# A change to a kernel

A Trainium2 kernel in raw Bass for eight cores. Each change is traced through the code before it is run; then its result is given, and at the end why.

## The inputs

From the reference program:

~~~python
D_MODEL = 2048
BATCH = 8
SEQ = 2048
DEPTH = 2
HEAD_DIM = 128
MIX_HEADS = D_MODEL // HEAD_DIM
MLA_HEADS = MIX_HEADS // 2
NSA_HEADS = MIX_HEADS // 4
MOBA_HEADS = MIX_HEADS - MLA_HEADS - NSA_HEADS
MIX_WIDTH = (MLA_HEADS + NSA_HEADS + MOBA_HEADS) * HEAD_DIM
ROPE_THETA = 500000.0
PARTIAL_ROT = HEAD_DIM // 4
QBLK = 128
MLA_Q_RANK = 512
MLA_KV_RANK = 512
MLA_NOPE = 128
MLA_ROPE = 64
MLA_V = HEAD_DIM
NSA_CMP_LEN = 32
NSA_CMP_STRIDE = 16
NSA_CMP_HIDDEN = HEAD_DIM
NSA_SEL_LEN = 64
NSA_SEL_TOPK = 16
NSA_WINDOW = 512
NSA_FORCE_SCORE = 1.0e4
MOBA_BLOCK = 256
MOBA_TOPK = 3
MOBA_QCHUNK = 64
MEM_LEN = 256
MEM_HEADS = 4
D_FF = 4 * D_MODEL
DEEPNORM_ALPHA = (2 * DEPTH) ** 0.25
DEEPNORM_BETA = (8 * DEPTH) ** -0.25
IN_WIDTH = sum(IN_SPLITS)
kernel_name = 'hybrid_mla_nsa_moba_deepnorm'
def setup_inputs(seed: int = 0) -> dict:
    key = jax.random.key(seed)
    ks = jax.random.split(key, 24)
    L, D = DEPTH, D_MODEL
    f32 = jnp.float32
    def w(k, shape, fan_in, scale=1.0):
        return jax.random.normal(k, shape, f32) * (scale * fan_in ** -0.5)
    def gain(k, shape):
        return 1.0 + 0.02 * jax.random.normal(k, shape, f32)
    def bias(k, shape):
        return 0.02 * jax.random.normal(k, shape, f32)
    return {
        'x': jax.random.normal(ks[0], (BATCH, SEQ, D), f32),
        'mem': jax.random.normal(ks[1], (BATCH, MEM_LEN, D), f32),
        'ln_in_g': gain(ks[2], (D,)),
        'ln_in_b': bias(ks[3], (D,)),
        'w_in': w(ks[4], (L, D, IN_WIDTH), D),
        'mla_q_norm': gain(ks[5], (L, MLA_Q_RANK)),
        'mla_kv_norm': gain(ks[6], (L, MLA_KV_RANK)),
        'mla_w_uq': w(ks[7], (L, MLA_Q_RANK, MLA_HEADS * (MLA_NOPE + MLA_ROPE)), MLA_Q_RANK),
        'mla_w_ukv': w(ks[8], (L, MLA_KV_RANK, MLA_HEADS * (MLA_NOPE + MLA_V)), MLA_KV_RANK),
        'nsa_cmp_w1': w(ks[9], (L, 2, NSA_CMP_LEN * HEAD_DIM, NSA_CMP_HIDDEN), NSA_CMP_LEN * HEAD_DIM),
        'nsa_cmp_w2': w(ks[10], (L, 2, NSA_CMP_HIDDEN, HEAD_DIM), NSA_CMP_HIDDEN),
        'nsa_cmp_pos': 0.1 * jax.random.normal(ks[11], (L, 2, NSA_CMP_LEN, HEAD_DIM), f32),
        'w_out': w(ks[12], (L, MIX_WIDTH, D), MIX_WIDTH, DEEPNORM_BETA),
        'ln1_g': gain(ks[13], (L, D)),
        'ln1_b': bias(ks[14], (L, D)),
        'mem_wq': w(ks[15], (L, D, D), D),
        'mem_wkv': w(ks[16], (L, D, 2 * D), D),
        'mem_wo': w(ks[17], (L, D, D), D, DEEPNORM_BETA),
        'ln2_g': gain(ks[18], (L, D)),
        'ln2_b': bias(ks[19], (L, D)),
        'mlp_w1': w(ks[20], (L, D, D_FF), D),
        'mlp_w2': w(ks[21], (L, D_FF, D), D_FF, DEEPNORM_BETA),
        'ln3_g': gain(ks[22], (L, D)),
        'ln3_b': bias(ks[23], (L, D)),
    }
~~~

## The kernel

This version passes the check below. Parts that the changes do not touch are left out, as marked.

~~~python
import ml_dtypes
import numpy as np
import concourse.bass as bass
import concourse.mybir as mybir
from concourse.bass_utils import run_bass_kernel_spmd
F32 = mybir.dt.float32
BF16 = mybir.dt.bfloat16
AF = mybir.ActivationFunctionType
ALU = mybir.AluOpType
AX = mybir.AxisListType
D = 2048
S_ = 2048
NT = 16
# ... lines 14 to 20 left out
class Tk:
    __slots__ = ("w", "r", "excl", "dead")
    def __init__(self, inherit=None):
        self.w = ()
        self.r = dict(inherit) if inherit else {}
        self.excl = False
        self.dead = None
# ... lines 28 to 30 left out
        self.tks = tks
        self.tk = tks[0]
    def __getitem__(self, k):
        return self.h[k]
class Sched:
    def __init__(self, nc):
# ... lines 37 to 44 left out
        self.dsem = {q: [[self._sem(), 0] for _ in range(n)] for q, n in (("sp", 16), ("pool", 16), ("act", 16))}
        self.drr = {q: 0 for q in self.dsem}
        self.total = 0
    def _sem(self):
        self.nsem += 1
        return self.nc.semaphore(f"sm{self.nsem}").__enter__()
# ... lines 51 to 102 left out
    def op(self, eng, fn, reads=(), writes=()):
        todo = self._waits(eng, self._gather(eng, reads, writes, False))
        for tok in todo[:-1]:
            self.e[eng].wait_ge(tok[0], tok[1])
        if todo and eng == "pool":
            self.e[eng].wait_ge(todo[-1][0], todo[-1][1])
        ins = fn(self.e[eng])
        if todo and eng != "pool":
            ins._wait_ge(todo[-1][0], todo[-1][1])
        if self.pcnt[eng] >= 30000:
            self.psem[eng] = self._sem()
            self.pcnt[eng] = 0
        self.pcnt[eng] += 1
        if eng == "pe":
            self.total += 1
        sem = self.psem[eng]
        ins.then_inc(sem, 1)
        tok = (sem, self.pcnt[eng], eng, self._snapshot(eng))
        for t in reads:
            t.r[eng] = tok
        for t in writes:
            t.w = (tok,)
            t.r = {}
        return tok
    def dma(self, q, out, in_, reads=(), writes=(), **kw):
        toks = self._gather(q, reads, writes, True)
        lst = self.dsem[q]
        i = self.drr[q]
        self.drr[q] = (i + 1) % len(lst)
        ent = lst[i]
        if ent[1] > 0:
            toks.append((ent[0], 16 * ent[1], "dma", None))
        for tok in self._waits(q, toks):
            self.e[q].wait_ge(tok[0], tok[1])
        ent[1] += 1
        self.e[q].dma_start(out=out, in_=in_, **kw).then_inc(ent[0], 16)
        tok = (ent[0], 16 * ent[1], "dma", self._snapshot(q))
        for t in reads:
            t.r[("d", ent[0].num)] = tok
        for t in writes:
            t.w = (tok,)
            t.r = {}
        return tok
# ... lines 146 to 162 left out
class Arena:
# ... lines 164 to 167 left out
    def alloc(self, name, shape, dt, at, nsub=1, adopt=None, view=None):
        nb = 4 if dt == F32 else 2
        for s in shape[1:]:
            nb *= s
        lo, hi = at, at + nb
        assert at % 32 == 0 and hi <= SB_SIZE, (name, at, hi)
        inh = {}
        keep = []
        for rec in self.recs:
            rlo, rhi, tks, rname = rec
            if rhi <= lo or rlo >= hi:
                keep.append(rec)
                continue
            for tk in tks:
                if tk.dead is None:
                    tk.dead = f"{rname} overwritten by {name}"
                _merge(inh, tk)
            if rlo < lo or rhi > hi:
                keep.append(rec)
        self.n += 1
        h = view
        if h is None:
            h = self.nc.alloc_sbuf_tensor_at(f"b{self.n}_{name}", list(shape), dt, offset=SB_BASE + at, align_bytes=32)
        tks = [Tk(inh) for _ in range(nsub)]
        if adopt is not None:
            for i, tk in enumerate(tks):
                w = {}
                for src in adopt(i):
                    for tok in src.w:
                        if tok[0].num not in w or w[tok[0].num][1] < tok[1]:
                            w[tok[0].num] = tok
                tk.w = tuple(w.values())
        keep.append((lo, hi, tks, name))
        self.recs = keep
        return Buf(h, tks)
class Rot:
    def __init__(self, bufs):
        self.bufs = bufs
        self.i = 0
    def next(self):
        b = self.bufs[self.i]
        self.i = (self.i + 1) % len(self.bufs)
        return b
# ... lines 211 to 244 left out
def make_consts():
# ... lines 246 to 291 left out
    nb = np.arange(8)
# ... lines 293 to 320 left out
W_SPECS = [("wi_" + n, [DEPTH, 128, 16, SLAB_N[n]]) for n, _ in IN_SLABS] + [
# ... lines 322 to 328 left out
def lay_out(inp):
# ... lines 330 to 356 left out
    for n in ("ln_in_g", "ln_in_b", "ln1_g", "ln1_b", "ln2_g", "ln2_b", "ln3_g", "ln3_b"):
        w[n] = c(inp[n])
    return w
A_H = 0
A_S1 = 65536
A_S2 = 81920
A_KR = 98304
A_NQ = 102400
A_KS = 118784
A_KW = 122880
A_VS = 126976
A_VW = 131104
A_NSM = 135232
A_MQ = 136704
A_MK = 153088
# ... lines 372 to 378 stand in the diff
    A = Arena(nc)
    def din(name, shape, dt=F32):
        return nc.dram_tensor(name, list(shape), dt, kind="ExternalInput").ap()
    def dscr(name, shape, dt):
        return nc.dram_tensor(name, list(shape), dt, kind="Internal").ap()
    x_d = din("x", [S_, D])
    mem_d = din("mem", [256, D])
    W = {n: din(n, s) for n, s in W_SPECS}
    C = {n: din(n, s, dt) for n, s, dt in CONST_SPECS}
    out_d = nc.dram_tensor("out", [S_, D], F32, kind="ExternalOutput").ap()
    hres = [dscr(f"hres{i}", [S_, D], F32) for i in range(3)]
    hres_tk = [[Tk() for _ in range(NT)] for _ in range(3)]
    memt_d = dscr("memt", [128, 2, 16, 128], BF16)
    memt_tk = Tk()
# ... lines 393 to 402 left out
    PS = nc.psum_tensor("ps", [128, 4096], F32).__enter__()
    PB = PS[:, :].bitcast(BF16)
    bank = [Tk() for _ in range(8)]
# ... lines 406 to 408 left out
    def nb(n):
        p = (bpos[0] + n - 1) // n * n % 6
        bpos[0] = (p + n) % 6
        return p
    def bk(i, a=0, b=512):
        return PS[:, i * 512 + a:i * 512 + b]
    def bkb(i, a=0, b=1024):
        return PB[:, i * 1024 + a:i * 1024 + b]
    ca = [A_C]
    def cbuf(name, shape, dt):
        nbytes = (4 if dt == F32 else 2)
        for s in shape[1:]:
            nbytes *= s
        b = A.alloc(name, shape, dt, ca[0])
        ca[0] += (nbytes + 31) // 32 * 32
        return b
    ident = cbuf("ident", [128, 128], BF16)
    tri = cbuf("tri", [128, 128], BF16)
    anti = cbuf("anti", [128, 128], BF16)
    p64 = cbuf("p64", [128, 128], BF16)
    p32 = cbuf("p32", [32, 32], BF16)
    small = cbuf("small", [128, 96], F32)
    small_tk = [Tk() for _ in range(96)]
    small_i = [0]
    accs = Rot([cbuf(f"acc{i}", [128, 128], F32) for i in range(3)])
    ones = cbuf("ones", [128, 128], BF16)
    epsc = cbuf("epsc", [128, 1], F32)
    qg = cbuf("qg", [128, 4], F32)
    kvg = cbuf("kvg", [128, 4], F32)
    cm0 = cbuf("cm0", [128, 256], BF16)
    S.op("dve", lambda e: e.memset(ones[:, :], 1.0), writes=[ones.tk])
# ... lines 440 to 445 stand in the diff
            i = 0
        small_i[0] = i + n
        return small[:, i:i + n], small_tk[i:i + n]
    def mm(out, lhsT, rhs, start, stop, reads, writes):
        tok = S.op("pe", lambda e: e.matmul(out, lhsT, rhs, start=start, stop=stop, skip_group_check=True),
                   reads=reads, writes=writes)
        if casts and S.total >= casts[0][0]:
            k = Tk()
            k.w = (tok,)
            casts.pop(0)[1](k)
# ... lines 456 to 459 left out
    def w2_cast(l, i, after=()):
# ... lines 461 to 465 left out
    def tp(out, in_, reads, writes):
        return S.op("pe", lambda e: e.transpose(out, in_, ident[:, :]), reads=list(reads) + [ident.tk], writes=writes)
    def act(out, in_, func, reads, writes, **kw):
        return S.op("act", lambda e: e.activation(out, in_, func, **kw), reads=reads, writes=writes)
    def cp(eng, out, in_, reads, writes):
        if eng == "act":
            return act(out, in_, AF.Copy, reads, writes)
        return S.op(eng, lambda e: e.tensor_copy(out, in_), reads=reads, writes=writes)
    def tt(out, a, b, op, reads, writes, eng="dve"):
# ... lines 475 to 478 left out
    def stt(out, a, s, b, op0, op1, reads, writes, **kw):
        return S.op("dve", lambda e: e.scalar_tensor_tensor(out=out, in0=a, scalar=s, in1=b, op0=op0, op1=op1, **kw),
                    reads=reads, writes=writes)
# ... lines 482 to 489 left out
    class Slots:
# ... lines 491 to 494 left out
        def at(self, when, fn):
            self.n += 1
            self.q.append((when, self.n, fn))
            self.q.sort(key=lambda e: e[:2])
# ... lines 499 to 502 left out
        def flush(self):
            while self.q:
                self.q.pop(0)[2]()
        def until(self, cond):
            while not cond():
                self.q.pop(0)[2]()
    slots = Slots()
    class LN:
        def __init__(self, g_ap, b_ap, g_at, b_at, hb_ats, dst, dst_tk, hT, evac, space, trbank, spread=False):
            self.g = A.alloc("ln_g", [128, D], F32, g_at)
            self.b = A.alloc("ln_b", [128, D], F32, b_at)
            if spread:
                for v, ap in ((self.g, g_ap), (self.b, b_ap)):
                    S.op("pool", lambda e: e.memset(v[:, :], 0.0), writes=[v.tk])
                    S.dma("sp", v[0:128:32, :], ap.partition_broadcast(4), writes=[v.tk])
            else:
                S.dma("sp", self.g[:, :], g_ap.partition_broadcast(128), writes=[self.g.tk])
# ... lines 520 to 525 stand in the diff
            tok = S.op("dve", lambda e: e.memset(self.acc[:, :], 0.0), reads=[], writes=[self.acc.tk])
# ... lines 527 to 535 stand in the diff
        def square(self, t, y, hf):
            sq, sqk = self.part(t, 4 + hf)
            act(self.junk[:, :], y[:, hf * 1024:(hf + 1) * 1024], AF.Square, [y.tk, sqk], [self.junk.tk, sqk], accum_out=sq)
        def norm(self, t, y, st):
            a0 = t * 8
            s12, sk = sm(2)
            S.op("dve", lambda e: e.tensor_reduce(out=s12, in_=self.acc[:, a0:a0 + 8].rearrange("p (a b) -> p a b", a=2),
                                                  axis=AX.X, op=ALU.add), reads=self.acck[a0:a0 + 8], writes=sk)
            ts(s12, s12, 1.0 / D, None, ALU.mult, None, sk, sk)
            mean = s12[:, 0:1]
            q, qk = sm()
            stt(q, mean, mean, epsc[:, 0:1], ALU.mult, ALU.subtract, sk + [epsc.tk], qk)
            sd, sdk = sm()
            act(sd, q, AF.Sqrt, qk + sk, sdk, scale=-1.0, bias=s12[:, 1:2])
            st["sd"] = (sd, sdk)
            stt(y[:, :], y[:, :], mean, self.g[:, :], ALU.subtract, ALU.mult, [y.tk, self.g.tk] + sk, [y.tk])
        def norm2(self, t, y, st):
            sd, sdk = st["sd"]
            rstd, rk = sm()
            S.op("dve", lambda e: e.reciprocal(rstd, sd), reads=sdk, writes=rk)
            stt(y[:, :], y[:, :], rstd, self.b[:, :], ALU.mult, ALU.add, [y.tk, self.b.tk] + rk, [y.tk])
            dk = [self.dst_tk[t]] if self.dst_tk is not None else []
            S.dma("sp", self.dst[t * 128:(t + 1) * 128, :], y[:, :], reads=[y.tk], writes=dk)
            if self.hT is None:
                st["free"] = True
        def cast(self, t, y, st):
# ... lines 562 to 567 stand in the diff
                tp(bkb(p + j // 8, (j % 8) * 128, (j % 8 + 1) * 128), st["hb"][:, j * 128:(j + 1) * 128],
                   [st["hb"].tk], [bank[p + j // 8]])
            for g2 in range(2):
                if callable(self.hT):
                    o, otk = self.hT(t, g2)
                else:
                    o, otk = self.hT[:, g2 * 8:(g2 + 1) * 8, t * 128:(t + 1) * 128], self.hT.tks[t]
                cp(self.evac, o, bkb(p + g2).rearrange("p (j q) -> p j q", j=8), [bank[p + g2]], [otk])
            st["done"] = True
        def go(self, t, y, after=None):
            st = {"free": False, "done": False}
            w = max(slots.now + 1500, self.next)
            self.next = w + self.space
            slots.at(w, lambda: self.norm(t, y, st))
            slots.at(w + 3000, lambda: self.norm2(t, y, st))
            if self.hT is not None:
# ... lines 584 to 590 stand in the diff
    trot = Rot([4, 6])
    def load_in(l, n, at, after=()):
        b = A.alloc("wi" + n, [128, 16, SLAB_N[n]], BF16, at)
        S.dma("pool", b[:, :, :], W["wi_" + n][l], reads=list(after), writes=[b.tk])
        return b
    def rope(raw, raw_tk, out, out_tk, pb, pb_tk, R, tab, pm, prb, t1, t2):
        mm(PS[0:R, prb * 512:prb * 512 + 512], pm[0:R, 0:R], raw, True, True, [pm.tk, raw_tk], [bank[prb]])
        tt(t1[0:R, :], pb, tab[0:R, 0, :], ALU.mult, [pb_tk, tab.tk], [t1.tk])
        tt(t2[0:R, :], PS[0:R, prb * 512:prb * 512 + 512], tab[0:R, 1, :], ALU.mult, [bank[prb], tab.tk], [t2.tk])
        tt(out, t1[0:R, :], t2[0:R, :], ALU.add, [t1.tk, t2.tk], [out_tk])
    def in_proj(l, hT, wA, wB, ln_in=None):
        T_ = {}
# ... lines 603 to 673 left out
        def compress():
# ... lines 675 to 692 left out
            def part(i):
                src = srcs[i]
                a = mrot.next()
                for ll in range(32):
                    rhs = src[:, ll, 0:127] if ll < 16 else src[:, ll - 16, 1:128]
                    mm(bk(a, 0, 127), cw[i][:, ll, :], rhs, ll == 0, ll == 31, [cw[i].tk, src.tk], [bank[a]])
                b = mrot.next()
                for ll in range(32):
                    mm(bk(b, 0, 1), cw[i][:, ll, :], pos[i][:, ll:ll + 1], ll == 0, ll == 31, [cw[i].tk, pos[i].tk], [bank[b]])
                cc, cck = sm()
                cp("dve", cc, bk(b, 0, 1), [bank[b]], cck)
                X, U = xg[:, 0:127], ug[:, 0:127]
                ts(X, bk(a, 0, 127), cc, None, ALU.add, None, [bank[a]] + cck, [xg.tk])
                tt(U, X, X, ALU.mult, [xg.tk], [ug.tk])
                ts(U, U, 0.0713548162726, 1.5957691216057308, ALU.mult, ALU.add, [ug.tk], [ug.tk])
                tt(U, U, X, ALU.mult, [ug.tk, xg.tk], [ug.tk])
                act(U, U, AF.Sigmoid, [ug.tk], [ug.tk])
                tt(hid[:, 0:127], U, X, ALU.mult, [ug.tk, xg.tk], [hid.tk])
                def fin():
                    o = mrot.next()
                    if i == 0:
                        mm(bk(o, 0, 127), cw2[0][:, :], hid[:, 0:127], True, True, [cw2[0].tk, hid.tk], [bank[o]])
                        cp("dve", kcT[:, 0:127], bk(o, 0, 127), [bank[o]], [kcT.tk])
                    else:
                        mm(PS[0:127, o * 512:o * 512 + 128], hid[:, 0:127], cw2[1][:, :], True, True,
                           [cw2[1].tk, hid.tk], [bank[o]])
                        cp("dve", vca[0:127, 0:128], PS[0:127, o * 512:o * 512 + 128], [bank[o]], [vca.tk])
                return fin
# ... lines 721 to 737 left out
        wG = load_in(l, "G", A_S1)
        tabs = Rot([A.alloc("rtab", [128, 2, 512], F32, A_S0 + 4096 * i) for i in range(2)])
# ... lines 740 to 744 left out
        wH = load_in(l, "H", A_S2)
        mk = A.alloc("mk", [128, 4, S_], BF16, A_MK, nsub=16)
        mks = lambda h: (lambda cs: mk[:, h, cs])
        feat(wG, [(h * 128, mks(h), (lambda c, h=h: mk.tks[h * 4 + c]), True) for h in range(4)], 32, "rope32", p32, tabs)
        flush_pend()
        wI = load_in(l, "I", A_S0)
# ... lines 751 to 759 stand in the diff
            ts(kmf[:, :], kmf[:, :], 1.0 / 256, None, ALU.mult, None, [kmf.tk], [kmf.tk])
            cp("dve", kmh[:, :], kmf[:, :], [kmf.tk], [kmh.tk])
            tt(kmf[:, :], kmf[:, :], kmh[:, :], ALU.subtract, [kmf.tk, kmh.tk], [kmf.tk])
            cp("dve", kml[:, :], kmf[:, :], [kmf.tk], [kml.tk])
        def rms_job(w, g, dst):
            acc = accs.next()
            acck = [Tk() for _ in range(16)]
            tok = S.op("dve", lambda e: e.memset(acc[:, :], 0.0), writes=[acc.tk])
# ... lines 768 to 771 left out
            for t in range(NT):
                b = mrot.next()
                mm16(b, 512, lambda kt: hT[:, kt, t * 128:(t + 1) * 128], lambda kt: w[:, kt, :], [hT.tks[t], w.tk])
# ... lines 775 to 777 left out
                sd, sdk = sm()
                act(sd, ss, AF.Sqrt, [acck[t]], sdk)
                r, rk = sm()
# ... lines 781 to 807 left out
        T_.update(mv=mv, vsw=vsw, gate=gate, ks=ks, kw=kw, nq=nq, kr=kr, kcT=kcT, vca=vca, mq=mq, mk=mk, cq=cq,
                  ckv=ckv, kmh=kmh, kml=kml)
# ... lines 810 to 812 left out
        st = []
# ... lines 814 to 865 left out
    def dense_block(j, ents, k_ap, k_tk, q_ap, q_tk, v_ap, v_tk, scale, final, extra=None, paired=None):
        out = []
        st_ = {"o": None, "first": True}
# ... lines 869 to 874 left out
        for si, e in enumerate(ents):
# ... lines 876 to 879 left out
            def Sf(d, entries=entries):
# ... lines 881 to 891 left out
                xs = [a for a in add if a[3] == d]
# ... lines 893 to 930 left out
    def plain_final(kt, j, ons, evac):
        def final(o, later):
            rv, rk = sm(2)
# ... lines 934 to 952 left out
    def up_gen(T_, w, H, tabs, tmp_at, evac):
# ... lines 954 to 958 left out
        for c in range(4):
# ... lines 960 to 988 left out
            for t in range(4 * c, 4 * c + 4, 2):
                first = True
                b = frot.next()
                for u in range(2):
                    for kt in range(4):
                        mm(bk(b, u * 256, u * 256 + 256), ckv[:, kt, (t + u) * 128:(t + u + 1) * 128], w[:, kt, 640:896],
                           first, kt == 3, krd, [bank[b]])
                        first = False
# ... lines 997 to 1002 left out
    class Fold:
# ... lines 1004 to 1006 left out
        def place(self, mem_at, kv_at, ring_ats, st_ats, evac, fbank):
            self.memT = A.alloc("memT", [128, 2, 16, 128], BF16, mem_at)
            S.dma("sp", self.memT[:, :, :, :], memt_d, reads=[memt_tk], writes=[self.memT.tk])
            self.kv = A.alloc("fkv", [128, 4, 256], BF16, kv_at)
            self.ring = list(ring_ats)
            self.sts = Rot([A.alloc("fst", [128, 1024], BF16, a) for a in st_ats])
            self.evac, self.fbank = evac, fbank
            self.slabs = {}
            self.nl = self.u
        def load(self, last):
            l, u = self.l, self.nl
            if u > last:
                return
            self.nl += 1
            side, h, i = u // 32, u % 32 // 8, u % 8
            at = self.ring[u % len(self.ring)]
            if i < 4:
                b = A.alloc("fw", [128, 16, 128], BF16, at)
                S.dma("pool", b[:, :, :], W["wkv"][l, 16 * side + h * 4 + i], writes=[b.tk])
            else:
                b = A.alloc("fw", [128, 4, 512], BF16, at)
                S.dma("pool", b[:, :, :], W["wo" if side else "wqt"][l, h * 4 + i - 4], writes=[b.tk])
            self.slabs[u] = b
        def gen(self, n):
# ... lines 1031 to 1033 left out
            for _ in range(n):
# ... lines 1035 to 1049 left out
                for hf in range(2):
                    b = self.fbank()
                    if side == 0:
                        first = True
                        for z in range(2):
                            for kt in range(4):
                                mm(bk(b, z * 256, z * 256 + 256), w[:, kt, (hf * 2 + z) * 128:(hf * 2 + z + 1) * 128],
                                   kv[:, kt, :], first, kt == 3, [w.tk, kv.tk], [bank[b]])
                                first = False
# ... lines 1059 to 1075 left out
    def attention(l, T_):
# ... lines 1077 to 1088 left out
        kmh, kml = T_["kmh"], T_["kml"]
# ... lines 1090 to 1098 left out
        def sel_gate():
            first = True
            for T in range(8, 16):
                for h in range(4):
                    col = ((T - 8) * 4 + h) * 8
                    for km in (kmh, kml):
                        mm(bk(MB, col, col + 8), mq[:, h, T * 128:(T + 1) * 128], km[:, h * 8:(h + 1) * 8], first, True,
                           [mq.tks[h * 4 + T // 4], km.tk], [bank[MB]])
                        first = False
# ... lines 1108 to 1192 left out
        fold = Fold(l)
# ... lines 1194 to 1199 left out
        def nsa_final(h, j, gi, acc, ab):
            def final(o, later):
                rv, rk = sm(2)
# ... lines 1203 to 1219 left out
        def cmp_step(j, h0, acc, imp, cm):
# ... lines 1221 to 1229 left out
            def PV(P, later):
# ... lines 1231 to 1235 left out
                rv, rk = sm(4)
# ... lines 1237 to 1301 left out
        after = []
        for j in range(8):
            acc, ab = accs_[j % 2]
# ... lines 1305 to 1346 left out
        wo_slabs = [None] * 4
# ... lines 1348 to 1351 left out
        for p in range(4):
# ... lines 1353 to 1356 left out
            for z in range(2):
# ... lines 1358 to 1360 left out
                def rp(j, lo_=lo_, hi_=hi_):
                    def f(entries, d):
                        r = []
                        for kt, col, q0, n in entries:
                            b_ = col // 512
                            src = lo_ if b_ == 0 else hi_
# ... lines 1367 to 1380 left out
            if p < 3:
# ... lines 1382 to 1384 left out
                fill.add(up_gen(T_, wu, nxt, utabs, u_at, "dve"))
                tot += 112 * 216.0
                if p == 0:
                    fold.place(PBs, PBs + 8192, [PBs + 10240 + 4096 * i for i in range(3)], [PBs + 22528, A_SC + 20544],
                               "dve", frot.next)
                    fill.add(fold.gen(32 - fold.u))
                    tot += (32 - fold.u) * 8 * 216.0
            if p == 0:
                steps[16].prep = lambda: early.update(w=up_load(l, 2, w_at))
            if p == 3:
                load_wout(0, A_S1)
# ... lines 1396 to 1408 stand in the diff
    LG, LB = 102400, 110592
    def load_res(y, src, t):
        S.dma("sp", y[:, :], hres[src][t * 128:(t + 1) * 128, :], reads=[hres_tk[src][t]], writes=[y.tk])
    class Ring:
        def __init__(self, bufs):
            self.bufs = bufs
            self.st = [None] * len(bufs)
            self.i = 0
        def next(self):
            i = self.i
            self.i = (i + 1) % len(self.bufs)
            st = self.st[i]
# ... lines 1421 to 1438 stand in the diff
                stt(y[:, c * 512:(c + 1) * 512], y[:, c * 512:(c + 1) * 512], float(ALPHA), bk(b), ALU.mult, ALU.add,
                    [y.tk, bank[b], ak], [y.tk, ak], accum_out=a)
                if c % 2 == 1:
                    ln.square(t, y, c // 2)
                if c == 3:
                    ring.st[yi] = ln.go(t, y)
                slots.tick(216.0 * K)
# ... lines 1446 to 1469 stand in the diff
        S.dma("sp", fah[1][:, :, :], fa_d[1], reads=[fa_tk[1]], writes=[fah[1].tk])
        fb = [None] * 8
        for m in range(4):
            fb[m] = A.alloc(f"fb{m}", [128, D], BF16, A_S2 + 4096 * m)
        fb[4] = A.alloc("fb4", [128, D], BF16, A_KR)
        fb[5] = A.alloc("fb5", [128, D], BF16, 126976)
        fb[6] = A.alloc("fb6", [128, D], BF16, 131072)
        for m in range(7):
            S.dma("sp", fb[m][:, :], fb_d[m], reads=[fb_tk[m]], writes=[fb[m].tk])
        PT = A.alloc("PT", [128, 8, S_], BF16, A_MQ, nsub=32)
# ... lines 1480 to 1482 left out
        for c in range(4):
            cs = slice(c * 512, (c + 1) * 512)
            for h in range(4):
# ... lines 1486 to 1506 left out
                slots.tick(6912)
        while pend:
            pend.pop(0)()
        slots.flush()
        phase(f"xo{l}")
        fb[7] = A.alloc("fb7", [128, D], BF16, A_S1)
        S.dma("sp", fb[7][:, :], fb_d[7], reads=[fb_tk[7]], writes=[fb[7].tk])
        HB = [[[A.alloc("HB", [128, 8, 512], BF16, A_H + 8192 * (4 * k + 2 * i + j), nsub=4) for j in range(2)]
               for i in range(2)] for k in range(2)]
        def hout(t, g2):
            b = HB[t // 8][g2][t % 8 // 4]
            return b[:, :, (t % 4) * 128:(t % 4 + 1) * 128], b.tks[t % 4]
        ln = LN(W["ln2_g"][l], W["ln2_b"][l], LG, LB, HBA, hres[dst], hres_tk[dst], hout, "act", 8200, lambda: 6)
        slabs = {n: w1_load(l, n) for n in range(2)}
# ... lines 1521 to 1527 stand in the diff
    def w1_load(l, n):
        b = A.alloc("w1s", [128, 16, 256], BF16, SLAB_AT[n % 4], nsub=2)
        S.dma("pool", b[:, :, :], W["w1"][l, n], writes=b.tks)
        return b
    def sub(out, a, b, op, reads, writes, parts=2):
# ... lines 1533 to 1535 left out
    def mlp_up(l, HB, slabs, ring, tail):
        st0 = [ring.st[i] for i in (3, 0, 1, 2)]
# ... lines 1538 to 1540 left out
        rrs = Rot([A.alloc("rr", [128, 2, 512], BF16, 65536 + 2048 * i) for i in range(2)])
# ... lines 1542 to 1545 left out
        def poll():
            while waiting and waiting[0][0]():
                waiting.pop(0)[1]()
# ... lines 1549 to 1579 left out
        def group(units, work, after=None):
# ... lines 1581 to 1589 left out
            def lhs(p, n, k):
# ... lines 1591 to 1608 left out
            def prod(p, pair, first):
                for u, (n, blk) in enumerate(units):
                    b = 2 * pair + u
                    r = rhs(p, blk)
                    for k in range(8):
                        a, ak = lhs(p, n, k)
# ... lines 1615 to 1707 left out
    def mlp(l, HB, slabs, ring, src, dst, dst_tk, last):
# ... lines 1709 to 1786 left out
        acc = accs.next()
# ... lines 1788 to 1791 left out
        junk = A.alloc("mjunk", [128, 512], BF16, 100352)
        GB = W["ln3_g"][l], W["ln3_b"][l]
        def stats(t0, n, buf, bk_):
            a0 = t0 * 8
            s12 = buf[:, 0:2 * n].rearrange("p (t a) -> p t a", a=2)
            S.op("dve", lambda e: e.tensor_reduce(out=s12, in_=acc[:, a0:a0 + 8 * n].rearrange("p (t a b) -> p t a b", a=2, b=4),
                                                  axis=AX.X, op=ALU.add), reads=acck[a0:a0 + 8 * n], writes=bk_)
            ts(buf[:, 0:2 * n], buf[:, 0:2 * n], 1.0 / D, None, ALU.mult, None, bk_, bk_)
            q, sd, r, nbias = (buf[:, (2 + i) * n:(3 + i) * n] for i in range(4))
            tt(q, s12[:, :, 0], s12[:, :, 0], ALU.mult, bk_, bk_)
            tt(q, s12[:, :, 1], q, ALU.subtract, bk_, bk_)
            act(sd, q, AF.Sqrt, bk_ + [eps2c.tk], bk_, bias=eps2c[:, 0:1])
            S.op("dve", lambda e: e.reciprocal(r, sd), reads=bk_, writes=bk_)
            stt(nbias, s12[:, :, 0], -1.0, r, ALU.mult, ALU.mult, bk_, bk_)
            return s12[:, :, 0], r, nbias
        def row_done(T, tok):
# ... lines 1808 to 1814 stand in the diff
            gq = A.alloc("ngq", [128, 512], F32, 98304)
            bq = A.alloc("nbq", [128, 512], F32, 202496 + 4096)
            pcs = Rot(pcs.bufs[:2])
            todo = [(c, t) for c in range(4) for t in range(8)]
            held = {}
# ... lines 1820 to 1825 left out
            for i, (c, t) in enumerate(todo):
                if t == 0:
                    S.dma("pool", gq[:, :], GB[0][c * 512:(c + 1) * 512].partition_broadcast(128), writes=[gq.tk])
                    S.dma("pool", bq[:, :], GB[1][c * 512:(c + 1) * 512].partition_broadcast(128), writes=[bq.tk])
# ... lines 1830 to 1833 left out
                p = held.pop(i)
                act(p[:, :], p[:, :], AF.Identity, [p.tk, sb.tk], [p.tk], scale=r[:, t:t + 1], bias=nbias[:, t:t + 1])
                tt(p[:, :], p[:, :], gq[:, :], ALU.mult, [p.tk, gq.tk], [p.tk])
                tt(p[:, :], p[:, :], bq[:, :], ALU.add, [p.tk, bq.tk], [p.tk])
                w = [dst_tk[t]] if dst_tk is not None and c == 0 else []
                tok = S.dma("pool", dst[t * 128:(t + 1) * 128, c * 512:(c + 1) * 512], p[:, :], reads=[p.tk], writes=w)
                if c > 0:
                    row_done(t, tok)
                yield
# ... lines 1843 to 1849 stand in the diff
                box["m"], box["r"], _ = stats(T, 1, buf, [buf.tk])
            def h1(h):
                y = yap(t, 2 * h, 2)
                stt(y, y, box["m"][:, 0:1], gl["g"][:, h * 1024:h * 1024 + 1024], ALU.subtract, ALU.mult,
                    tks[2 * h:2 * h + 2] + [gl["g"].tk, buf.tk], tks[2 * h:2 * h + 2])
            def h2(h):
                y = yap(t, 2 * h, 2)
                stt(y, y, box["r"][:, 0:1], gl["b"][:, h * 1024:h * 1024 + 1024], ALU.mult, ALU.add,
                    tks[2 * h:2 * h + 2] + [gl["b"].tk, buf.tk], tks[2 * h:2 * h + 2])
                w = [dst_tk[T]] if dst_tk is not None and h == 0 else []
                tok = S.dma("sp", dst[T * 128:(T + 1) * 128, h * 1024:h * 1024 + 1024], y, reads=tks[2 * h:2 * h + 2], writes=w)
# ... lines 1861 to 1869 left out
        for ui, u in enumerate(units):
# ... lines 1871 to 1883 left out
            first, final = c == 0, c == 3
# ... lines 1885 to 1892 left out
            def evac(base, ts_, cq, tps, head, fin):
                if fin or len(tps) == 1:
                    for tp_ in tps:
                        t, b = ts_ + tp_, base + tp_
                        y, yk = yap(t, cq), ytk(t, cq)
                        if fin:
# ... lines 1899 to 1901 left out
                            act(junk[:, :], y, AF.Square, [yk, acck[i + 4]], [junk.tk, acck[i + 4]],
                                accum_out=acc[:, i + 4:i + 5])
# ... lines 1904 to 2050 left out
        hT = A.alloc("hT", [128, 16, S_], BF16, A_H, nsub=16)
# ... lines 2052 to 2059 left out
        def tr(t):
# ... lines 2061 to 2069 left out
        def opening(t, half):
# ... lines 2071 to 2077 left out
            elif half == 0:
                tr(t + 2)
# ... lines 2080 to 2082 left out
        return nxt["wA"], nxt["wB"], opening, hT
    def wB_ready(nxt, l):
        nxt["wB"] = load_in(l + 1, "B", A_S2)
    hT = A.alloc("hT", [128, 16, S_], BF16, A_H, nsub=16)
    XA = [A_MQ, A_MQ + 8192, A_S0, A_S0 + 8192, A_KS]
    xr = Rot([A.alloc("x", [128, D], F32, a) for a in XA])
    xs = {}
    def ldx(t):
        if t < NT + 2:
            xs[t] = xr.next()
            src = x_d[t * 128:(t + 1) * 128, :] if t < NT else mem_d[(t - NT) * 128:(t - NT + 1) * 128, :]
# ... lines 2094 to 2108 stand in the diff
    for t in range(3, 5):
        ldx(t)
    sts = {}
# ... lines 2112 to 2133 stand in the diff
            S.op("dve", lambda e: e.tensor_reduce(out=s12, in_=ln0.acc[:, a0:a0 + 8].rearrange("p (a b) -> p a b", a=2),
                                                  axis=AX.X, op=ALU.add), reads=ln0.acck[a0:a0 + 8], writes=sk)
            ts(m, s12[:, 0:1], 1.0 / D, None, ALU.mult, None, sk, [mk_])
            q, qk = sm()
            tt(q, m, m, ALU.mult, [mk_], qk)
            stt(q, s12[:, 1:2], 1.0 / D, q, ALU.mult, ALU.subtract, sk + qk, qk)
# ... lines 2140 to 2152 stand in the diff
            tp(bkb(p + j // 8, (j % 8) * 128, (j % 8 + 1) * 128), st["hb"][:, j * 128:(j + 1) * 128], [st["hb"].tk], [bank[p + j // 8]])
        mts = A.alloc("mts", [128, 16, 128], BF16, A_NQ + 4096 * mt)
        for g2 in range(2):
            cp("act", mts[:, g2 * 8:(g2 + 1) * 8, :], bkb(p + g2).rearrange("p (j q) -> p j q", j=8), [bank[p + g2]], [mts.tk])
        S.dma("sp", memt_d[:, mt, :, :], mts[:, :, :], reads=[mts.tk], writes=[memt_tk])
    def ln_norm(v):
        if v < NT + 2:
# ... lines 2160 to 2169 stand in the diff
        elif v < NT + 2:
            mem_trans(v - NT, sts[v])
    def ln_in(t, half):
        def each(*todo):
# ... lines 2174 to 2190 stand in the diff
    for l in range(DEPTH):
# ... lines 2192 to 2200 stand in the diff
        nxt = mlp(l, HB, slabs, ring, 2, out_d if last else hres[0], None if last else hres_tk[0], last)
        if not last:
            wA, wB, opening, hT = nxt
    slots.flush()
    S.finish()
# ... lines 2206 to 2223 left out
~~~

## The check

Each version is built for the chip and then run in the instruction-level simulator with its race detector on. The run must end, and the outputs must be finite and agree with the reference within bounds. A version can fail by a data race, a semaphore race, a deadlock, NaN or inf, wrong values, a read of memory that it has not written, or a refusal by the build. The simulator fills memory that was never written with NaN and refuses most reads of bytes that still belong to an earlier tile.

## Change 1, to the kernel above

~~~diff
--- before.py
+++ after.py
@@ -372,7 +372,7 @@
 A_MV = 169472
 A_S0 = 185984
 A_TAIL = 202368
-A_C = 208896
+A_C = 208800
 def build_program():
     nc = bass.Bass("TRN2", target_bir_lowering=False)
     S = Sched(nc)
@@ -440,6 +440,8 @@
     S.op("dve", lambda e: e.memset(epsc[:, :], 1e-5), writes=[epsc.tk])
     eps2c = cbuf("eps2c", [128, 1], F32)
     S.op("dve", lambda e: e.memset(eps2c[:, :], 1e-5 / ALPHA ** 2), writes=[eps2c.tk])
+    rn = cbuf("rn", [128, 32], F32)
+    rn_tk = [Tk() for _ in range(32)]
     def sm(n=1):
         i = small_i[0]
         if i + n > 96:
@@ -520,6 +522,7 @@
                 S.dma("sp", self.b[:, :], b_ap.partition_broadcast(128), writes=[self.b.tk])
             self.hb = Rot([A.alloc("ln_hb", [128, D], BF16, a) for a in hb_ats])
             self.dst, self.dst_tk, self.hT, self.evac, self.space, self.trbank = dst, dst_tk, hT, evac, space, trbank
+            self.halves = False
             self.junk = A.alloc("ln_junk", [128, 1024], BF16, A_TAIL + 4224)
             self.acc = accs.next()
             self.acck = [Tk() for _ in range(128)]
@@ -527,9 +530,8 @@
             for k in self.acck:
                 k.w = (tok,)
             self.next = 0.0
-            if spread:
-                for v in (self.g, self.b):
-                    S.op("dve", lambda e: e.stream_shuffle(v[:, :], v[:, :], [0] * 32), reads=[v.tk], writes=[v.tk])
+        def spread(self, v):
+            S.op("dve", lambda e: e.stream_shuffle(v[:, :], v[:, :], [0] * 32), reads=[v.tk], writes=[v.tk])
         def part(self, t, c):
             i = t * 8 + c
             return self.acc[:, i:i + 1], self.acck[i]
@@ -562,6 +564,13 @@
             st["hb"] = self.hb.next()
             act(st["hb"][:, :], y[:, :], AF.Copy, [y.tk], [st["hb"].tk])
             st["free"] = True
+        def trans1(self, t, st, g2):
+            p = self.trbank()
+            for j in range(8):
+                tp(bkb(p, j * 128, (j + 1) * 128), st["hb"][:, (g2 * 8 + j) * 128:(g2 * 8 + j + 1) * 128], [st["hb"].tk], [bank[p]])
+            cp(self.evac, self.hT[:, g2 * 8:(g2 + 1) * 8, t * 128:(t + 1) * 128], bkb(p).rearrange("p (j q) -> p j q", j=8),
+               [bank[p]], [self.hT.tks[t]])
+            st["done"] = g2 == 1
         def trans(self, t, st):
             p = self.trbank()
             for j in range(16):
@@ -584,7 +593,11 @@
                 slots.at(w + 8000, lambda: self.cast(t, y, st))
                 if after is not None:
                     slots.at(w + 8000, after)
-                slots.at(w + 12500, lambda: self.trans(t, st))
+                if self.halves:
+                    for g2 in range(2):
+                        slots.at(w + 11000 + 3450 * g2, lambda g2=g2: self.trans1(t, st, g2))
+                else:
+                    slots.at(w + 12500, lambda: self.trans(t, st))
             elif after is not None:
                 slots.at(w + 3000, after)
             return st
@@ -751,9 +764,9 @@
         cq = A.alloc("cq", [128, 4, S_], BF16, A_S1, nsub=16)
         junk = A.alloc("junk", [128, 512], BF16, A_TAIL)
         cns = Rot([A.alloc("cn", [128, 512], BF16, A_TAIL + 1024 + 1024 * i) for i in range(3)])
-        kmf = A.alloc("kmf", [128, 32], F32, A_TAIL + 6208)
-        kmh = A.alloc("kmh", [128, 32], BF16, A_TAIL + 6336)
-        kml = A.alloc("kml", [128, 32], BF16, A_TAIL + 6400)
+        kmf = A.alloc("kmf", [128, 32], F32, A_TAIL + 6048)
+        kmh = A.alloc("kmh", [128, 32], BF16, A_TAIL + 6208)
+        kml = A.alloc("kml", [128, 32], BF16, A_TAIL + 6272)
         def kmean():
             S.op("dve", lambda e: e.tensor_reduce(out=kmf[:, :], in_=mk[:, :, :].rearrange("p h (n k) -> p (h n) k", k=256),
                                                   axis=AX.X, op=ALU.add), reads=mk.tks, writes=[kmf.tk])
@@ -1396,13 +1409,14 @@
                 load_wout(1, A_S2)
                 load_wout(2, PBs)
                 load_wout(3, PBs + 16384)
+                y0 = None if l else first_row()
             run_attn(steps, Ps, lambda i, n: tot / (n - 6) if i >= 2 else 0.0)
             fill.drain()
             cur = nxt
         orot.bufs[:] = [4, 5, 6]
         frot.bufs[:] = [7]
         orot.i = frot.i = 0
-        return wo_slabs, fold
+        return wo_slabs, fold, y0
     R0 = 186112
     YA = [R0, R0 + 8192, 118784]
     HBA = [202496]
@@ -1421,18 +1435,19 @@
             if st is not None:
                 slots.until(lambda: st["free"])
             return i, self.bufs[i]
-    def sweep(ln, ring, src, K, lhs, lhs_tk, rhs, rhs_tk, between=None):
-        pre = {}
+    def sweep(ln, ring, load, K, lhs, lhs_tk, rhs, rhs_tk, between=None, banks=None, pre=None):
+        pre = pre or {}
+        banks = banks or (lambda: nb(1))
         def ld(t):
-            if t < NT:
+            if t < NT and t not in pre:
                 pre[t] = ring.next()
-                load_res(pre[t][1], src, t)
+                load(pre[t][1], t)
         ld(0)
         ld(1)
         for t in range(NT):
-            yi, y = pre.pop(t)
+            yi, y = pre[t]
             for c in range(4):
-                b = nb(1)
+                b = banks()
                 for k in range(K):
                     mm(bk(b), lhs(k, t), rhs(k, c), k == 0, k == K - 1, [lhs_tk(k, t), rhs_tk(k, c)], [bank[b]])
                 a, ak = ln.part(t, c)
@@ -1446,24 +1461,61 @@
                 if c == 2:
                     ld(t + 2)
                 if between is not None:
-                    between(t, c)
-    def out_proj(l, wos, fold, src, dst):
+                    between(t, c, pre)
+    def load_x(y, t):
+        S.dma("sp", y[:, :], x_d[t * 128:(t + 1) * 128, :], writes=[y.tk])
+    def spread_in(name, ap, at):
+        v = A.alloc(name, [128, D], F32, at)
+        S.op("pool", lambda e: e.memset(v[:, :], 0.0), writes=[v.tk])
+        S.dma("sp", v[0:128:32, :], ap.partition_broadcast(4), writes=[v.tk])
+        S.op("dve", lambda e: e.stream_shuffle(v[:, :], v[:, :], [0] * 32), reads=[v.tk], writes=[v.tk])
+        return v
+    def row_scale(y, t, g, g_tk):
+        stt(y[:, :], y[:, :], rn[:, 2 * t + 1:2 * t + 2], g, ALU.subtract, ALU.mult, [y.tk, rn_tk[2 * t + 1]] + g_tk, [y.tk])
+    def row_shift(y, t, b):
+        stt(y[:, :], y[:, :], rn[:, 2 * t:2 * t + 1], b[:, :], ALU.mult, ALU.add, [y.tk, rn_tk[2 * t], b.tk], [y.tk])
+    def first_row():
+        y = A.alloc("y", [128, D], F32, R0)
+        load_x(y, 0)
+        row_scale(y, 0, *(lambda g: (g[:, :], [g.tk]))(spread_in("lni_g", W["ln_in_g"], R0 + 8192)))
+        row_shift(y, 0, spread_in("lni_b", W["ln_in_b"], R0 + 8192))
+        return y
+    def out_proj(l, wos, fold, y0, src, dst):
         hc = A.alloc("hT", [128, 16, S_], BF16, A_H, nsub=16, view=hT.h, adopt=lambda t: [catt[k].tks[t // 2] for k in range(16)])
-        ring = Ring([A.alloc("y", [128, D], F32, a) for a in YA])
+        if l == 0:
+            gs = spread_in("lni_g", W["ln_in_g"], 118784)
+            gi = PS[:, 1024:3072]
+            gk = bank[2:6]
+            for i in range(4):
+                act(bk(2 + i), gs[:, i * 512:(i + 1) * 512], AF.Copy, [gs.tk], [bank[2 + i]])
+            bi = spread_in("lni_b", W["ln_in_b"], 177920)
+            ring = Ring([y0] + [A.alloc("y", [128, D], F32, a) for a in YA[1:]])
+            pre = {0: ring.next()}
+        else:
+            ring = Ring([A.alloc("y", [128, D], F32, a) for a in YA])
+            pre = {}
         ln = LN(W["ln1_g"][l], W["ln1_b"][l], LG, LB, HBA, hres[dst], hres_tk[dst], hc, "act", 8000, lambda: 6)
+        ln.halves = l == 0
         fah = [None, None]
-        fold.place(169728, 133120, [A_KR, 126976, 177920, 182016], [131072], "act", lambda: nb(1))
+        fold.place(169728, 133120, [A_KR, 126976] + ([177920, 182016] if l else []), [131072], "act", (lambda: nb(1)) if l else lambda: 7)
         fill.add(fold.gen(32))
         per = 32 * 1728.0 / 46
-        def between(t, c):
+        def between(t, c, pre):
             if t > 0:
                 fill.run(per)
             if t == 13 and c == 0:
                 fill.drain()
+            if l == 0 and t + 1 < NT:
+                if c == 2:
+                    row_scale(pre[t + 1][1], t + 1, gi, gk)
+                if c == 3:
+                    row_shift(pre[t + 1][1], t + 1, bi)
+            if (t, c) == ((13, 0) if l else (14, 3)):
                 fah[0] = A.alloc("fa0", [128, 16, 512], BF16, 169728)
                 S.dma("sp", fah[0][:, :, :], fa_d[0], reads=[fa_tk[0]], writes=[fah[0].tk])
-        sweep(ln, ring, src, 16, lambda k, t: hc[:, k, t * 128:(t + 1) * 128], lambda k, t: hc.tks[t],
-              lambda k, c: wos[c][:, k, :], lambda k, c: wos[c].tk, between)
+        mains = Rot([0, 1])
+        sweep(ln, ring, (lambda y, t: load_res(y, src, t)) if l else load_x, 16, lambda k, t: hc[:, k, t * 128:(t + 1) * 128],
+              lambda k, t: hc.tks[t], lambda k, c: wos[c][:, k, :], lambda k, c: wos[c].tk, between, None if l else mains.next, pre)
         return hc, fah, ring
     def cross(l, hT, fah, ring, src, dst):
         fah[1] = A.alloc("fa1", [128, 16, 512], BF16, A_S1)
@@ -1521,7 +1573,7 @@
         ring.bufs.append(A.alloc("y", [128, D], F32, A_S1 + 4096))
         ring.st.append(None)
         ring.i = 3
-        sweep(ln, ring, src, 8, lambda k, t: PT[:, k, t * 128:(t + 1) * 128], lambda k, t: PT.tks[(t // 4) * 8 + k],
+        sweep(ln, ring, lambda y, t: load_res(y, src, t), 8, lambda k, t: PT[:, k, t * 128:(t + 1) * 128], lambda k, t: PT.tks[(t // 4) * 8 + k],
               lambda k, c: fb[k][:, c * 512:(c + 1) * 512], lambda k, c: fb[k].tk)
         return HB, slabs, ring
     SLAB_AT = [169728, 177920, 69632, 186112]
@@ -1808,7 +1860,7 @@
             if dst_tk is not None:
                 dst_tk[T].w = tuple(dst_tk[T].w) + (tok,)
         def norm0():
-            sb = A.alloc("nst", [128, 48], F32, 208640)
+            sb = A.alloc("nst", [128, 48], F32, 101376)
             _, r, nbias = stats(0, 8, sb, [sb.tk])
             yield
             pcs = Rot([A.alloc("npc", [128, 512], F32, 202496 + 2048 * i) for i in range(3)])
@@ -1843,7 +1895,7 @@
         gl = {}
         def norm1(t):
             T = 8 + t
-            buf = A.alloc("ns1", [128, 6], F32, 208640 + 32 * t)
+            buf = A.alloc("ns1", [128, 6], F32, 101632 + 32 * t)
             box = {}
             tks = yb[t // 2].tks[(t % 2) * 4:(t % 2) * 4 + 4]
             def a():
@@ -2094,15 +2146,13 @@
             S.dma("sp", xs[t][:, :], src, writes=[xs[t].tk])
     S.dma("sp", ident[:, :], C["ident"], writes=[ident.tk])
     ldx(0)
-    ln0 = LN(W["ln_in_g"], W["ln_in_b"], A_NQ, A_NQ + 8192, [A_KR, A_TAIL], hres[0], hres_tk[0], hT, "act", 0, trot.next, spread=True)
+    ln0 = LN(W["ln_in_g"], W["ln_in_b"], A_NQ, A_NQ + 8192, [A_KR, A_TAIL], None, None, hT, "act", 0, trot.next, spread=True)
     ldx(1)
     x0 = Tk()
     x0.w = xs[0].tk.w
     wB = load_in(0, "B", A_S2, [x0])
     ldx(2)
-    x2 = Tk()
-    x2.w = xs[2].tk.w
-    wA = load_in(0, "A", A_S1, [x2])
+    wA = load_in(0, "A", A_S1)
     for n, b in (("tri", tri), ("anti", anti), ("p64", p64), ("p32", p32)):
         S.dma("sp", b[:, :], C[n], writes=[b.tk])
     S.dma("sp", cm0[:, :], C["cmpmask"][0], writes=[cm0.tk])
@@ -2112,22 +2162,22 @@
     mv0 = {}
     def ln_stats(t):
         y = xs[t]
-        if t % 2 == 0:
+        if t % 3 != 1:
+            for hf in range(2):
+                a, ak = ln0.part(t, hf)
+                act(ln0.junk[:, :], y[:, hf * 1024:(hf + 1) * 1024], AF.Copy, [y.tk, ak], [ln0.junk.tk, ak], accum_out=a)
+                ln0.square(t, y, hf)
+        else:
             st, sk = sm(24)
             for c in range(4):
                 S.op("dve", lambda e: e.bn_stats(st[:, 6 * c:6 * c + 6], y[:, c * 512:(c + 1) * 512]), reads=[y.tk],
                      writes=sk[6 * c:6 * c + 6])
             mv0[t] = st, sk
-        else:
-            for hf in range(2):
-                a, ak = ln0.part(t, hf)
-                act(ln0.junk[:, :], y[:, hf * 1024:(hf + 1) * 1024], AF.Copy, [y.tk, ak], [ln0.junk.tk, ak], accum_out=a)
-                ln0.square(t, y, hf)
     def ln_coef(t):
         y = xs[t]
-        r, rk = sm()
+        r, rk = rn[:, 2 * t:2 * t + 1], rn_tk[2 * t]
+        m, mk_ = rn[:, 2 * t + 1:2 * t + 2], rn_tk[2 * t + 1]
         sd, sdk = sm()
-        m, mk_ = ln0.part(t, 0)
         if t not in mv0:
             a0 = t * 8
             s12, sk = sm(2)
@@ -2140,13 +2190,23 @@
             act(sd, q, AF.Sqrt, qk + [epsc.tk], sdk, bias=epsc[:, 0:1])
         else:
             st, sk = mv0.pop(t)
-            v, vk = ln0.part(t, 1)
-            S.op("dve", lambda e: e.bn_aggr(ln0.acc[:, t * 8:t * 8 + 2], st), reads=sk, writes=[mk_, vk])
-            act(sd, v, AF.Sqrt, [vk, epsc.tk], sdk, bias=epsc[:, 0:1])
+            ag, agk = sm(2)
+            S.op("dve", lambda e: e.bn_aggr(ag, st), reads=sk, writes=agk)
+            act(sd, ag[:, 1:2], AF.Sqrt, agk + [epsc.tk], sdk, bias=epsc[:, 0:1])
+            cp("dve", m, ag[:, 0:1], agk, [mk_])
         stt(y[:, :], y[:, :], m, ln0.g[:, :], ALU.subtract, ALU.mult, [y.tk, ln0.g.tk, mk_], [y.tk])
-        S.op("dve", lambda e: e.reciprocal(r, sd), reads=sdk, writes=rk)
-        stt(y[:, :], y[:, :], r, ln0.b[:, :], ALU.mult, ALU.add, [y.tk, ln0.b.tk] + rk, [y.tk])
-        S.dma("sp", hres[0][t * 128:(t + 1) * 128, :], y[:, :], reads=[y.tk], writes=[hres_tk[0][t]])
+        S.op("dve", lambda e: e.reciprocal(r, sd), reads=sdk, writes=[rk])
+    def ln_rows(v):
+        if v < NT + 2:
+            st = sts[v]
+            st["hb"] = ln0.hb.next()
+            y = xs.pop(v)
+            if v < NT:
+                r, rk = rn[:, 2 * v:2 * v + 1], rn_tk[2 * v]
+                stt(st["hb"][:, :], y[:, :], r, ln0.b[:, :], ALU.mult, ALU.add, [y.tk, ln0.b.tk, rk], [st["hb"].tk])
+            else:
+                act(st["hb"][:, :], y[:, :], AF.Copy, [y.tk], [st["hb"].tk])
+            ldx(v + 5)
     def mem_trans(mt, st):
         p = trot.next()
         for j in range(16):
@@ -2160,10 +2220,6 @@
             sts[v] = {}
             if v < NT:
                 ln_coef(v)
-    def ln_cast(v):
-        if v < NT + 2:
-            ln0.cast(v, xs.pop(v), sts[v])
-            ldx(v + 5)
     def ln_tr(v):
         if v < NT:
             ln0.trans(v, sts[v])
@@ -2174,17 +2230,17 @@
             for f, v in todo:
                 f(v)
         i = None if t is None else 2 * t + half
-        st_, no_, ca_, tr_ = ln_stats, ln_norm, ln_cast, ln_tr
-        first = {None: ((st_, 0), (st_, 1), (no_, 0), (ca_, 0), (tr_, 0), (no_, 1), (ca_, 1), (st_, 2), (tr_, 1)),
-                 0: ((st_, 3), (no_, 2), (ca_, 2)), 1: ((tr_, 2), (st_, 4), (no_, 3)), 2: ((ca_, 3), (tr_, 3), (st_, 5), (no_, 4)),
-                 3: ((ca_, 4), (st_, 6), (no_, 5)), 4: ((tr_, 4),), 5: ((ca_, 5), (st_, 7), (no_, 6))}
+        st, no, ro, tr = ln_stats, ln_norm, ln_rows, ln_tr
+        first = {None: ((st, 0), (ln0.spread, ln0.g), (ln0.spread, ln0.b), (no, 0), (ro, 0), (tr, 0), (st, 1), (no, 1), (ro, 1), (st, 2)),
+                 0: ((tr, 1), (no, 2), (ro, 2), (st, 3)), 1: ((tr, 2), (no, 3), (st, 4)), 2: ((ro, 3), (no, 4)),
+                 3: ((tr, 3), (st, 5)), 4: ((ro, 4), (no, 5), (st, 6)), 5: ((tr, 4), (ro, 5), (no, 6), (st, 7))}
         if i in first:
             each(*first[i])
         elif half == 0:
             ln_tr(t + 2)
         else:
+            ln_rows(t + 3)
             ln_norm(t + 4)
-            ln_cast(t + 3)
             if t + 5 < NT:
                 ln_stats(t + 5)
     opening = ln_in
@@ -2192,9 +2248,9 @@
         last = l == DEPTH - 1
         phase(f"in{l}")
         T_ = in_proj(l, hT, wA, wB, opening)
-        wos, fold = attention(l, T_)
+        wos, fold, y0 = attention(l, T_)
         phase(f"out{l}")
-        hT, fah, ring = out_proj(l, wos, fold, 0, 1)
+        hT, fah, ring = out_proj(l, wos, fold, y0, 0, 1)
         phase(f"sc{l}")
         HB, slabs, ring = cross(l, hT, fah, ring, 1, 2)
         phase(f"mlp{l}")
~~~

### Trace

1. Hunks in order.
- `A_C` goes from 208896 to 208800: every `cbuf` moves down 96 bytes.
- New `rn` [128,32] F32 with 32 tokens `rn_tk`.
- `LN.halves`; `spread` becomes a method; `trans1` transposes 8 blocks into one bank; `go` schedules two `trans1` calls.
- `kmf/kmh/kml` move to `A_TAIL+6048/6208/6272`.
- `attention` calls `first_row()` at p == 3 for l == 0 and returns `y0`.
- `sweep` takes `load`, `banks`, `pre`.
- New `load_x`, `spread_in`, `row_scale`, `row_shift`, `first_row`.
- `out_proj` at l == 0: gain in PSUM banks 2-5, bias at 177920, mains in banks 0/1, fold in bank 7, `fa0` allocated at (14,3).
- `cross` passes a load lambda.
- `nst` moves to 101376, `ns1` to 101632+32t.
- `ln0` loses its `hres[0]` store; `wA` loses its wait on `x2`.
- `ln_stats` splits by `t % 3`; `ln_coef` writes `rn`; `ln_rows` replaces `ln_cast`; the opening schedule is new.

2. Space. The `cbuf` sum: ident, tri, anti, p64 at 256 each = 1024; p32 64; small 384; accs 1536; ones 256; epsc 32; qg 32; kvg 32; cm0 512; eps2c 32. Total 3904, old end 212800. With `rn` (128 bytes) the new end is 208800+3904+128 = 212832, 32 bytes higher. About 208 KiB is usable, so next to nothing remains. `SB_SIZE` itself is left out.

3. Does anything printed reach `ident` at 208800? `ln_junk` ends at 202368+4224+2048 = 208640. The third `npc` ends at 202496+6144 = 208640, as does `nbq`. `kml` spans 208640-208704, `kmh` 208576-208640, `kmf` 208416-208544; all starts divide by 32. Old `nst` would have ended at 208832, and it moved. `nst` is now 101376-101568, directly after `mjunk` (100352+1024); `ns1` at t=7 spans 101856-101880, below 102400. `cns` ends at `A_TAIL+4096`. Other tenants of these ranges are in lines left out.

4. Opening schedule. With i = 2t+half: `first` covers None and 0-5. From t=3, half 0 gives tr(t+2), half 1 gives ro(t+3), no(t+4), st(t+5). Row 5: st at i=3, no at 4, ro at 5, tr at 6. Row 7: st at 5, no at 7, ro at 9, tr at 10. Row 8: st at 7, no at 9, ro at 11. Row 17: no at t=13, ro at t=14, tr at t=15. Each row runs st, no, ro, tr in order. `ldx(v+5)` follows the last read of row v, and st(5) at i=3 follows ro(0). Both `spread` calls precede no(0). The two `hb` buffers: ro(v) must follow tr(v-2). ro2 follows tr0, ro3 follows tr1, ro4 follows tr2, ro5 follows tr3, ro6 (i=7) follows tr4 (i=5), ro7 (i=9) follows tr5 (i=6). No buffer is refilled before its transpose is issued.

5. Statistics. `small` rotates over 96 columns. Is a `bn_stats` block overwritten before `bn_aggr`? Row 4: st at i=1, then only ro3 before no(4). Row 7: st ends i=5, no(7) at i=7. Row 10: st ends i=11, no(10) at i=13. The printed `sm` calls between are few; `in_proj`'s opening part is left out. On the ACT path, columns 0,1 hold sums and 4,5 squares; 2,3,6,7 stay at the memset zero. The mean now goes to `rn`, so column 0 survives. `act(sd, ag[:, 1:2], ...)` and `cp("dve", m, ag[:, 0:1], agk, [mk_])` both list `agk`. `rn` columns 0-31 are written for rows 0-15 in `ln_coef`, well before `out_proj`. `ln_rows` computes ((x-m)·g)·r+b into bf16, reading `rk`.

6. `first_row`. `y` occupies 186112-194304, `lni_g` and then `lni_b` 194304-202496. The second allocation marks the first dead after `row_scale` is issued, and inherits its read token through `_merge`, so the pool memset waits on that read. Order inside `spread_in`: memset, DMA to partitions 0/32/64/96, shuffle, chained by `v.tk`. Is 186112-202496 free while step p == 3 of `run_attn` still runs? Its last 128 bytes overlap `A_TAIL` (202368-202496), which held the in-projection `junk`. `PBs`, `Ps`, `u_at` and `w_at` are defined in lines left out, so the overlap cannot be tested.

7. `out_proj`, l == 0, SBUF. `gs` at 118784-126976 is read by four ACT copies, then reallocated as the third `y` (`YA[2]`), which inherits those reads. The second `y` at 194304 inherits the `row_shift` read of `lni_b`. `bi` spans 177920-186112. `memT` at 169728 is 8192 bytes and ends at 177920. The fold ring drops 177920 and 182016 for l == 0. `fa0` is 16384 bytes, 169728-186112, and covers `bi`. Its allocation comes at (14,3), after `row_shift(pre[15][1], 15, bi)` in the same call, the last use. `fill.drain()` at (13,0) has finished with `memT`.

8. PSUM. `act(bk(2 + i), ...)` writes fp32 to PSUM, a 4-byte dtype as the Trainium skill page "PSUM — Partial Sum Buffer" requires of ScalarE. `row_scale` has one PSUM tensor input, `gi` (columns 1024-3072, banks 2-5), which meets that page's one-PSUM-input limit. The skill page "Advanced Engine Details and Errata" states that trn2 can read several banks in one instruction. Does a matmul overwrite the gain? Mains use `Rot([0, 1])`, fold uses `lambda: 7`, `trans1` uses 6 only. The old `trans` used banks 6 and 7, hence `halves`. `bkb(p, j*128, ...)` for j=7 ends at 1024 bf16, one bank. The second half's transposes write `bank[6]` and so wait for the first evacuation. `cross` later writes banks 2-5 through tokens that carry the DVE reads. With one fold bank, hf=1 matmuls need hf=0's evacuation issued first; that evacuation is in lines left out, inside the `hf` loop.

9. Sweep by hand. `pre[0]` is slot 0 and `ld(0)` skips it. `ld(1)` takes slot 1. At t=0, c=2: `ld(2)` takes slot 2, then `row_scale` row 1; c=3: `row_shift` row 1. At t=1, c=2: `ld(3)` takes slot 0, where `ring.st[0]` was set at (0,3), so `slots.until` makes sure that the cast has run first. At t=14, row 15 was loaded at (13,2) and is scaled at (14,2). Every row is normalised before its residual `stt`, with `rn[2t+1]` the mean and `rn[2t]` the reciprocal. `load_x` writes `y.tk`, ordering it after earlier readers. For l == 1, `hres[0]` comes from `mlp`, and `hres_tk[0][t]` is written at c == 0 or h == 0 before `row_done` appends.

10. Removed wait. `wA` no longer follows `xs[2]`; it writes `A_S1` (65536-81920), apart from the x buffers, so only timing depended on that edge.

11. Weighing. No fault follows from the printed lines. The riskiest new access is the four-bank PSUM read of `gi` in `row_scale`, closed by `gk = bank[2:6]` in its reads together with `mains = Rot([0, 1])`, `lambda: 7` and `trans1`. Open points rest on unprinted lines: the early use of R0 during attention, and `SB_SIZE`. The version is expected to pass.

Verdict before the run: it passes the check (chance of passing: 71 in 100).

### Result

The version passed the check.

## Why change 1 passed

A near version read memory that it had not written, or went out of bounds:

~~~text
RuntimeError: Attempt to read data for sbuf tensor b235_lni_g_11592 (id: 224) accessed memory that's potentially conflicting with
  - b111_vh_3942 (line 190, 
~~~

From that version to this one:

~~~diff
--- before.py
+++ after.py
@@ -1467,4 +1467,5 @@
     def spread_in(name, ap, at):
         v = A.alloc(name, [128, D], F32, at)
+        S.op("pool", lambda e: e.memset(v[:, :], 0.0), writes=[v.tk])
         S.dma("sp", v[0:128:32, :], ap.partition_broadcast(4), writes=[v.tk])
         S.op("dve", lambda e: e.stream_shuffle(v[:, :], v[:, :], [0] * 32), reads=[v.tk], writes=[v.tk])
~~~

The most exposed place is `spread_in`. Its DMA writes `v[0:128:32, :]`, which is partitions 0, 32, 64 and 96. The next line, `stream_shuffle(v[:, :], v[:, :], [0] * 32)`, names all 128 partitions as input. Before that read, the other 124 are written under the new name only by `S.op("pool", lambda e: e.memset(v[:, :], 0.0), writes=[v.tk])`. The token `v.tk` chains memset, DMA and shuffle. The `spread` branch of `LN` in the passing kernel has the same memset ahead of the same DMA.

The near version lacks that line. The simulator stopped on a read of `b235_lni_g_11592` "potentially conflicting with" `b111_vh_3942`, an earlier tenant of those bytes. The rule comes from the check and the message: most reads of bytes that still belong to an earlier tile are refused, and this one was. `A.alloc` passes on tokens for ordering but writes no bytes.

The message, as far as it is printed, names no instruction. The reader is likely the shuffle, since the DMA reads DRAM. Two buffers are named `lni_g`; the one hit is likely that of `first_row` at `R0 + 8192`, which is issued first. `vh` is allocated in lines left out.

With the mask `[0] * 32` the stale partitions likely never reach the output. The near version on a chip: not run.

The trace in hindsight. The forecast was right. Steps 7 to 9 decided it: `fa0` is allocated after the last read of `bi`, banks 2-5 are kept from matmuls, and each row is normalised before its residual. Step 6 listed memset, DMA and shuffle as an ordering chain but did not say that the memset is the sole writer of 124 partitions the shuffle reads; step 11 ranked `gi` riskiest instead. Steps 2, 3, 5, 6 and 8 rested partly on left-out lines, and step 10 assumed the extent of `wA` without `SLAB_N`. The result settles, for build and simulator only, that 212832 fits `SB_SIZE`, that early use of `R0` is ordered, and that one fold bank suffices.

To carry over. When a new buffer in reused SBUF is filled by a DMA to some partitions and then read by an instruction naming all 128, find the line that writes the remaining partitions under the new name before that read.
